# A change to a kernel

A Trainium2 kernel in raw Bass. Each change is traced through the code before it is run; then its result is given, and at the end why.

## The inputs

From the reference program:

~~~python
D_MODEL = 1024
BATCH = 1
SEQ = 512
DEPTH = 2
CHUNK = 64
Q_BLOCK = 128
N_MIXERS = 2
N_A = (DEPTH + 1) // 2
N_B = DEPTH // 2
MLA_HEADS = 8
MLA_NOPE = 128
MLA_ROPE = 64
MLA_V = 128
MLA_Q_RANK = 384
MLA_KV_RANK = 256
MLA_IN = MLA_Q_RANK + MLA_KV_RANK + MLA_ROPE
ROPE_THETA = 10000.0
DIFF_HEADS = 8
DIFF_HEAD_DIM = 64
DIFF_V = 2 * DIFF_HEAD_DIM
DIFF_IN = 3 * DIFF_HEADS * 2 * DIFF_HEAD_DIM
D_FF = -(-8 * D_MODEL // (3 * 256)) * 256
ALPHA = (2 * DEPTH) ** 0.25
BETA = (8 * DEPTH) ** -0.25
LN_EPS = 1e-5
RMS_EPS = 1e-6
NEG_BIG = -1e30
N_EVEN = (DEPTH + 1) // 2
N_ODD = DEPTH // 2
D_A = D_MODEL // 2
A_CONV = 3
D_B = D_MODEL // 2
POOL_WINDOWS = (2, 4, 8, 16)
POOL_GROUPS = len(POOL_WINDOWS)
POOL_GC = D_B // POOL_GROUPS
EV_IN = 3 * D_A + D_B
EV_MIX = D_A + D_B
D_C = D_MODEL // 2
HEAD_DIM = 64
H_C = D_C // HEAD_DIM
D_D = D_MODEL // 2
D_CONV = 31
OD_IN = 3 * D_C + H_C + 2 * D_D
OD_MIX = D_C + D_D
D_FF_2 = int(math.ceil((8 * D_MODEL / 3) / 256) * 256)
def setup_inputs(seed=0):
    out = dict(first_inputs(seed))
    for name, value in second_inputs(seed + 1).items():
        if name != "x":
            out[name + "_2"] = value
    return out
def setup_inputs(seed=0):
    import zlib
    import numpy as np
    out = dict(_drawn_inputs(seed))
    spreads = {}
    factors = {'mla_g_q': 8.0,
     'mla_g_kv': 8.0,
     'diff_lam_k1': 8.0,
     'diff_lam_q2': 8.0,
     'diff_g_sub': 23.6,
     'od_forget_b_2': 39.016,
     'od_dw_b_2': 8.0,
     'od_cn_g_2': 6.058,
     'od_cn_b_2': 8.0,
     'ev_pool_scale_2': 3.378}
    for name, (base, spread) in spreads.items():
        noise = np.random.default_rng([zlib.crc32(name.encode()), seed]).standard_normal(out[name].shape)
        drawn = base * np.exp(spread * noise) if base else spread * noise
        out[name] = __import__('jax').numpy.asarray(drawn.astype(out[name].dtype))
    for name, factor in factors.items():
        out[name] = (out[name] * factor).astype(out[name].dtype)
    return out
~~~

## The kernel

This version passes the check below. Parts that the changes do not touch are left out, as marked.

~~~python
import math
from contextlib import ExitStack, contextmanager
import concourse.bass as bass
import numpy as np
from concourse import mybir
F32 = mybir.dt.float32
F32R = mybir.dt.float32r
ALU = mybir.AluOpType
ACT = mybir.ActivationFunctionType
P = 128
S = 512
NB = S // P
D = 1024
KD = D // P
D_FF = 2816
HID = (12, 10)
QR, KVR = 384, 256
ROPE, NOPE = 64, 128
SLOT = 3072
# ... lines 20 to 25 stand in the diff
HD_SCALE = 64 ** -0.5
LAMBDA_INIT = 0.8 - 0.6 * math.exp(-0.3)
TAPS = 31
COUNTS = (D, D // 2, QR, KVR, P)
WINDOWS = (2, 4, 8, 16)
PADC, PADW = TAPS - 1, 16
PCOL, _n = {}, 0
for _name, _w in (("ln_g", 64), ("ln_b", 64), ("g_c", 5), ("g_sub", 1), ("conv_w", 12), ("pool_s", 4),
                  ("dw_w", 4 * TAPS), ("dw_b", 4), ("cn_g", 4), ("cn_b", 4), ("lam", 4), ("f_b", 1)):
    PCOL[_name] = _n
    _n += _w
NPAR = _n
CCOL, _n = {}, 0
for _name, _w in (("ident", P), ("dist", S), ("causal", P), ("invcnt", 64), ("slopes", 8)):
    CCOL[_name] = _n
    _n += _w
NCON = _n
RCOL = {"cos": 0, "sin": S, "mask": 2 * S}
OUT3 = (3072, 3072, 2048)
STREAM = (
# ... lines 46 to 53 stand in the diff
LATENTS = 5
SHIFT_FROM = 4
# ... lines 56 to 62 left out
class Count:
    def __init__(self):
        self.n, self.reg, self.slope = 0, None, 0
    def at(self, d=0):
        v = self.n + d
        return v if self.reg is None else self.reg * self.slope + v
    def add(self, k=1):
        self.n += k
@contextmanager
def counted_loop(eng, trips, slopes):
    start = {c: c.n for c in slopes}
    with eng.Fori(0, trips) as it:
        for c, k in slopes.items():
            c.reg, c.slope = it, k
        yield it
    for c, k in slopes.items():
        assert c.n - start[c] == k, (c.n - start[c], k)
        c.n, c.reg = start[c] + trips * k, None
def build(nc, xT, par, con, rcon, w, outT):
    ctx = ExitStack()
    with ctx:
        def sb(name, shape, dt=F32, stack=ctx):
            return stack.enter_context(nc.sbuf_tensor(name, shape, dt))
        def sem(name):
            return ctx.enter_context(nc.semaphore(name))
        raw = [sb(f"raw{i}", [P, SLOT]) for i in range(2)]
        whi = [sb(f"whi{i}", [P, SLOT], F32R) for i in range(2)]
        wlo = [sb(f"wlo{i}", [P, SLOT], F32R) for i in range(2)]
        X = sb("X", [P, KD, S])
        XH = sb("XH", [P, KD, S], F32R)
        XL = sb("XL", [P, KD, S], F32R)
        parm = sb("parm", [P, NPAR])
        cons = sb("cons", [P, NCON])
        ones = sb("ones", [P, P])
        inverse = sb("inverse", [P, len(COUNTS)])
# ... lines 98 to 103 stand in the diff
        gsub = sb("gsub", [P, 1])
        lam = sb("lam", [P, 8])
        spare = sb("spare", [1, 8])
        ident = cons[:, CCOL["ident"]:CCOL["ident"] + P]
        dist = cons[:, CCOL["dist"]:CCOL["dist"] + S]
        causal = cons[:, CCOL["causal"]:CCOL["causal"] + P]
        def pcol(name, i=0):
            return parm[:, PCOL[name] + i:PCOL[name] + i + 1]
        ph = ExitStack()
        HH = sb("HH", [P, HID[0], S], F32R, ph)
        HL = sb("HL", [P, HID[0], S], F32R, ph)
        sil = [sb(f"sil{i}", [P, S], F32, ph) for i in range(2)]
        hf = [sb(f"hf{i}", [P, S], F32, ph) for i in range(2)]
# ... lines 117 to 125 left out
                a["Y"] = sb(f"{tag}Y", [P, KD, S], F32, ph)
# ... lines 127 to 153 left out
        EY = sb("EY", [P, KD, S], F32, ph)
        ec = sb("ec", [P, S], F32, ph)
        ez = sb("ez", [P, 2 + S], F32, ph)
        eu = [sb(f"eu{i}", [P, PADW + S], F32, ph) for i in range(3)]
        EP = sb("EP", [P, 4, S], F32, ph)
        EPH = sb("EPH", [P, 4, S], F32R, ph)
        EPL = sb("EPL", [P, 4, S], F32R, ph)
# ... lines 161 to 163 left out
        lfz, lfa, lfe, lfu, lfl, lfd, lfi, lfr = (sb(f"lf{n}", [8, S], F32, lf_stack) for n in "zaeuldir")
        lf_stack.close()
        FO = attention_buffers(ph, "f", 1, True)
        fQ = [sb(f"fQ{i}", [P, S], F32, ph) for i in range(2)]
        fK = [sb(f"fK{i}", [P, S], F32, ph) for i in range(2)]
        fV = [sb(f"fV{i}", [P, NB, P], F32, ph) for i in range(2)]
        fVT = sb("fVT", [P, S], F32, ph)
        fB = [sb(f"fB{m}", [P, S], F32, ph) for m in range(2)]
        fBD = [sb(f"fBD{m}", [P, NB, P], F32, ph) for m in range(2)]
        fz = [sb(f"fz{i}", [P, PADC + S], F32, ph) for i in range(4)]
        fsig = sb("fsig", [P, S], F32, ph)
        cum = sb("cum", [8, S], F32, ph)
        ph.close()
        bank = [ctx.enter_context(nc.psum_tensor(f"bank{i}", [P, S], F32)) for i in range(8)]
        par_in = sem("par_in")
# ... lines 179 to 184 stand in the diff
        gate_done = sem("gate_done")
        aux_done = sem("aux_done")
        aux_free = sem("aux_free")
        exp_done = sem("exp_done")
        p_ready = sem("p_ready")
        src_ready = sem("src_ready")
        act_hi = sem("act_hi")
        act_lo = sem("act_lo")
        x_final = sem("x_final")
        norm_in = sem("norm_in")
        norm_out = sem("norm_out")
        var_ready = sem("var_ready")
        root_ready = sem("root_ready")
        latent_lo = sem("latent_lo")
        first_in = [sem(f"first_in{k}") for k in range(KD)]
        first_hi = sem("first_hi")
        first_lo = sem("first_lo")
        x_split = sem("x_split")
        rope_ready = sem("rope_ready")
        cum_ready = sem("cum_ready")
        mem_ready = sem("mem_ready")
        small_dve = sem("small_dve")
        small_act = sem("small_act")
        small_pe = sem("small_pe")
        step = sem("step")
        stored = sem("stored")
        block = ctx.enter_context(nc.Block())
        @block.sync
        def _(sp):
            chunk = 3 * P
            for k in range(KD):
# ... lines 216 to 218 left out
                if k == 1:
                    sp.dma_start(raw[1][:, 0:3072], w["mla_in"][1]).then_inc(raw_ready[1], 16)
            sp.dma_start(parm[:], par).then_inc(par_in, 16)
            sp.dma_start(cons[:], con).then_inc(par_in, 16)
            sp.dma_start(rtab[:], rcon).then_inc(par_in, 16)
            unit = Count()
            unit.add(2)
            def load(src, size):
                s = unit.n % 2
                if unit.n >= 2:
                    sp.wait_ge(lo_ready, unit.at(-1))
                sp.dma_start(raw[s][:, 0:size], src).then_inc(raw_ready[s], 16)
# ... lines 231 to 251 left out
        def _(act):
            unit, tiles, srcs, auxf, gates, small = (Count() for _ in range(6))
            def split_w(size):
                s = unit.n % 2
                arrived = unit.n // 2 * 16 + 16 * s
                if unit.reg is not None:
                    arrived = unit.reg * 16 + arrived
                act.wait_ge(raw_ready[s], arrived)
                if unit.n >= 2:
                    act.wait_ge(w_used, unit.at(-1))
                act.copy(whi[s][:, 0:size], raw[s][:, 0:size]).then_inc(hi_ready, 1)
                unit.add()
            def split_x(dst, src):
                act.wait_ge(src_ready, srcs.at(1))
                act.copy(dst, src).then_inc(act_hi, 1)
                srcs.add()
            def split_at(dst, src, sem_, value):
                act.wait_ge(sem_, value)
                act.copy(dst, src).then_inc(act_hi, 1)
            def scale_shift(j, norm):
                g, b = pcol("ln_g", KD * norm + j), pcol("ln_b", KD * norm + j)
                act.wait_ge(src_ready, srcs.at(1))
                if norm != LAST_NORM:
                    act.activation(XH[:, j, :], X[:, j, :], ACT.Identity, bias=b, scale=g).then_inc(act_hi, 1)
                act.activation(X[:, j, :], X[:, j, :], ACT.Identity, bias=b, scale=g).then_inc(x_final, 1)
                srcs.add()
            def layer_norm(norm):
                for j in range(KD):
                    scale_shift(j, norm)
# ... lines 281 to 288 stand in the diff
                            act.wait_ge(tile_free, tiles.at(-2))
                        act.activation(sil[i][:], bank[2 * i][:], ACT.Silu).then_inc(gate_done, 1)
                        gates.add()
# ... lines 292 to 300 stand in the diff
                        if u < 3:
                            split_w(256 * n)
                        elif half == 0:
                            split_w(2048)
# ... lines 305 to 312 stand in the diff
            for k in range(KD):
                act.wait_ge(first_in[k], 32)
                act.copy(whi[0][:, k * chunk:(k + 1) * chunk], raw[0][:, k * chunk:(k + 1) * chunk])\
                   .then_inc(first_hi if k < KD - 1 else hi_ready, 1)
# ... lines 317 to 335 left out
            tiles.add(8)
            auxf.add(2)
# ... lines 338 to 345 stand in the diff
                    if j > 0:
                        auxf.add()
# ... lines 348 to 359 left out
            auxf.add()
            def diff_head(s, first, last):
# ... lines 362 to 368 stand in the diff
                    if last:
                        for k in ((0, 1), (2, 3), (4, 5), (6,))[j]:
                            split_x(XH[:, k, :], DF["Y"][:, k, :])
# ... lines 372 to 381 left out
            split_x(XH[:, 7, :], DF["Y"][:, 7, :])
            out_projection(2048)
# ... lines 384 to 404 stand in the diff
            act.activation(lfa[:], lfz[:], ACT.Abs).then_inc(small_act, 1)
            small.add()
            act.wait_ge(small_act, small.at())
            act.activation(lfe[:], lfa[:], ACT.Exp, scale=-1.0).then_inc(small_act, 1)
# ... lines 409 to 422 stand in the diff
            for g in range(4):
# ... lines 424 to 430 stand in the diff
                    if j == 5:
# ... lines 432 to 441 left out
            for i in range(4):
                act.wait_ge(src_ready, srcs.at(1))
                srcs.add()
                act.activation(FO["Y"][:, 4 + i, :], FO["Y"][:, 4 + i, :], ACT.Silu, bias=pcol("cn_b", i),
                               scale=pcol("cn_g", i)).then_inc(small_act, 1)
                small.add()
                split_at(XH[:, 4 + i, :], FO["Y"][:, 4 + i, :], small_act, small.at())
            out_projection(2048)
            layer_norm(5)
            ffn(0)
# ... lines 452 to 463 stand in the diff
                pool.tensor_tensor(dst, src, hi.bitcast(F32), ALU.subtract).then_inc(act_lo, 1)
                his.add()
            finals, vars_ = Count(), Count()
            def inverse_root():
                vars_.add()
                pool.wait_ge(var_ready, vars_.at())
                pool.tensor_tensor(root[:], st[:, 2 * NB:3 * NB], neg_half[:], ALU.pow).then_inc(root_ready, 1)
            def layer_norm(split=True):
                inverse_root()
                for j in range(KD if split else 0):
                    pool.wait_ge(x_final, finals.at(1))
                    pool.tensor_tensor(XL[:, j, :], X[:, j, :], XH[:, j, :].bitcast(F32), ALU.subtract).then_inc(act_lo, 1)
                    finals.add()
                    his.add()
# ... lines 478 to 487 stand in the diff
                        split_w(2048 if j < n - 1 else 256 * n)
                        split_x(HL[:, j, :], hf[j % 2][:], HH[:, j, :])
                    for u in range(4):
                        if u < 3:
                            split_w(256 * n)
                        elif half == 0:
                            split_w(2048)
                        elif next_size:
                            split_w(next_size)
# ... lines 497 to 501 left out
            for k in range(KD):
# ... lines 503 to 505 left out
                else:
                    pool.wait_ge(hi_ready, 1)
# ... lines 508 to 513 stand in the diff
            inverse_root()
            his.add(5)
# ... lines 516 to 527 stand in the diff
            ffn(3072)
# ... lines 529 to 535 stand in the diff
                split_w(3072)
            for j in range(6):
# ... lines 538 to 543 stand in the diff
            out_projection(2048)
# ... lines 545 to 570 stand in the diff
            out_projection(2048)
            layer_norm()
            ffn(0)
            layer_norm(split=False)
        @block.tensor
        def _(pe):
            unit, tiles, los, aux, ins_, roots, probs = (Count() for _ in range(7))
            last = {b: 0 for b in range(4, 8)}
            fresh = [False]
            def begin_unit():
                pe.wait_ge(lo_ready, unit.at(1))
                s = unit.n % 2
                fresh[0] = unit.n > 0
                unit.add()
                return s
            def product(out, s, off, xh, xl, start, stop):
                ins = pe.matmul(out, whi[s][:, off:off + P], xh, start=start, stop=False)
                if fresh[0]:
                    ins.then_inc(w_used, 1)
# ... lines 590 to 592 left out
            def claim(lag):
                if tiles.n >= lag:
                    pe.wait_ge(tile_free, tiles.at(1 - lag))
            def tile(s, b, offs, xh, xl, lag=4, wait_x=False):
                claim(lag)
                for k, off in enumerate(offs):
                    if wait_x:
                        pe.wait_ge(act_lo, los.at(k + 1))
                    ins = product(bank[b][:], s, off, xh[:, k, :], xl[:, k, :], k == 0, k == len(offs) - 1)
                ins.then_inc(tile_done, 1)
                tiles.add()
            def begin_together():
                s = begin_unit()
                pe.wait_ge(tile_free, tiles.at())
                return s
            def together(s, nt, ks, depth=KD):
                for k in ks:
                    pe.wait_ge(act_hi, los.at(k + 1 + LATENTS))
                    for which in (whi, wlo):
                        for t in range(nt):
                            ins = pe.matmul(bank[t][:], which[s][:, (k * nt + t) * P:(k * nt + t + 1) * P], XH[:, k, :],
                                            start=k == 0 and which is whi, stop=False)
                            if fresh[0]:
                                ins.then_inc(w_used, 1)
                                fresh[0] = False
                    pe.wait_ge(act_lo, los.at(k + 1))
                    for t in range(nt):
                        ins = pe.matmul(bank[t][:], whi[s][:, (k * nt + t) * P:(k * nt + t + 1) * P], XL[:, k, :],
                                        start=False, stop=k == depth - 1)
                        if k == depth - 1:
                            ins.then_inc(tile_done, 1)
                if ks and ks[-1] == depth - 1:
                    tiles.add(nt)
                    los.add(depth)
            def unit_tiles(nt, b0, xh=XH, xl=XL, depth=KD):
                s = begin_unit()
                for t in range(nt):
                    tile(s, (b0 + t) % 4, [(k * nt + t) * P for k in range(depth)], xh, xl)
            def out_projection(s, ks):
                together(s, 3, ks)
                s = begin_unit()
                for t in range(3):
                    tile(s, (3, 0, 1)[t], [(k * 3 + t) * P for k in range(KD)], XH, XL)
                    if t == 0:
                        first_mean()
                unit_tiles(2, 2)
# ... lines 639 to 659 left out
            def layer_norm(T=X, n=KD):
                from_dve()
                if T is not X:
                    from_dve()
                column_sums(7, 0, sq[0], n * P)
                column_sums(7, NB, sq[1], n * P).then_inc(norm_out, 1)
                if T is X:
                    pe.wait_ge(tile_free, tiles.at())
                column_sums(5, 0, T[:, n - 1, :], n * P)
                if T is X:
                    from_dve()
                column_sums(5, NB, sqt, n * P).then_inc(norm_out, 1)
                spread_root(6)
                from_dve()
                spread(7, st[:, 3 * NB:4 * NB])
# ... lines 675 to 677 left out
            def ffn():
                for half in range(2):
                    n = HID[half]
                    if half == 0:
                        s = begin_together()
                        together(s, 2, range(KD))
                        unit_tiles(2, 2)
                        trips = (n - 2) // 2
                    else:
                        trips = n // 2
                    with counted_loop(pe, trips, {unit: 2, tiles: 4}):
                        unit_tiles(2, 0)
                        unit_tiles(2, 2)
                    def down_unit(j, wait_x=False):
                        s = begin_unit()
                        for t in range(2):
                            tile(s, 2 * j + t, [(k * 2 + t) * P for k in range(n)], HH, HL, wait_x=wait_x and t == 0)
                    for u in range(4):
                        down_unit(u % 2, u == 0)
                        if half == 1 and u == 1:
                            first_mean()
                    los.add(n)
# ... lines 700 to 772 left out
            for p in range(4):
# ... lines 774 to 777 left out
                for j in range(8):
# ... lines 779 to 782 left out
                    half = slice(64 * m, 64 * m + 64)
# ... lines 784 to 810 left out
            def diff_head(i, first, last_one):
# ... lines 812 to 815 left out
                for j in range(4):
                    n = (j + 1) * P
                    for m in range(2):
                        half = slice(64 * m, 64 * m + 64)
# ... lines 820 to 865 left out
            for i in range(4):
                pe.wait_ge(act_lo, los.at(i + 1))
                claim(4)
                product(bank[i][:], s, i * P, EPH[:, i, :], EPL[:, i, :], True, True).then_inc(tile_done, 1)
                tiles.add()
            los.add(4)
            out_projection(begin_together(), range(KD))
# ... lines 873 to 886 stand in the diff
                if g == 0:
# ... lines 888 to 894 left out
                pe.wait_ge(tile_free, tiles.at())
                s = begin_unit()
                for j in range(8):
                    m, qb = j // 4, j % 4
                    b, n = 4 + j % 2, (qb + 1) * P
                    half = slice(64 * m, 64 * m + 64)
# ... lines 901 to 926 left out
        def _(dve):
            tiles, aux, los, steps, exps, gates, outs, roots, smalls = (Count() for _ in range(9))
            def link(ins):
                ins.then_inc(step, 1)
                steps.add()
                dve.wait_ge(step, steps.at())
            def take(op, n=1):
                dve.wait_ge(tile_done, tiles.at(n))
                op().then_inc(tile_free, n)
                tiles.add(n)
# ... lines 937 to 940 left out
            def copy_tile(dst, b):
                take(lambda: dve.tensor_copy(dst, bank[b][:]))
# ... lines 943 to 947 left out
            def accumulate(T, j, n):
# ... lines 949 to 951 left out
                elif j < n - 1:
                    dve.tensor_tensor(sqt[:], x, x, ALU.mult).then_inc(step, 1)
# ... lines 954 to 964 left out
                else:
                    dve.tensor_tensor(sqt[:], x, x, ALU.mult).then_inc(norm_in, 1)
            def normalise_tiles(T, n, done):
# ... lines 968 to 977 left out
                dve.scalar_tensor_tensor(nmr, mean, -1.0, root[:], ALU.mult, ALU.mult).then_inc(norm_in, 1)
                def mul(j):
                    dve.tensor_tensor(T[:, j, :], T[:, j, :], bank[6][:], ALU.mult).then_inc(step, 1)
# ... lines 981 to 985 left out
                for j in range(n):
                    if j > 0 and j + 1 < n:
# ... lines 988 to 996 stand in the diff
                roots.add()
            def residual(scale):
                for j in range(KD):
# ... lines 1000 to 1008 left out
                    else:
                        link(dve.scalar_tensor_tensor(x, x, scale, shift[:], ALU.mult, ALU.add))
                        take(lambda: dve.tensor_tensor(x, x, bank[b][:], ALU.add))
                        dve.wait_ge(tile_free, tiles.at())
                        accumulate(X, j, KD)
            def out_projection():
                residual(ALPHA)
            def ffn():
                for half in range(2):
                    n = HID[half]
                    with counted_loop(dve, n // 2, {tiles: 4, gates: 2, los: 2}):
                        for i in range(2):
                            dve.wait_ge(gate_done, gates.at(1))
                            dve.wait_ge(act_lo, los.at(-1))
                            take(lambda: dve.tensor_tensor(hf[i][:], sil[i][:], bank[2 * i + 1][:], ALU.mult), 2)
                            gates.add()
                            los.add()
                    if half == 0:
                        for j in range(KD):
                            take(lambda: dve.scalar_tensor_tensor(X[:, j, :], X[:, j, :], ALPHA, bank[j % 4][:], ALU.mult, ALU.add))
                    else:
                        residual(1.0)
# ... lines 1031 to 1039 left out
            def normalise(A, i, qb, col):
# ... lines 1041 to 1045 left out
                dve.tensor_scalar(row, row, A["rinv"][:, col:col + 1], None, ALU.mult).then_inc(p_ready, 1)
# ... lines 1047 to 1052 left out
            for k in range(KD):
                dve.wait_ge(first_in[k], 32)
                link(dve.tensor_copy(XH[:, k, :], X[:, k, :]))
                dve.tensor_tensor(XL[:, k, :], X[:, k, :], XH[:, k, :].bitcast(F32), ALU.subtract).then_inc(x_split, 1)
# ... lines 1057 to 1082 left out
            dve.wait_ge(tile_free, tiles.at())
# ... lines 1084 to 1087 left out
            dve.wait_ge(tile_free, tiles.at())
# ... lines 1089 to 1098 left out
            dve.wait_ge(tile_free, tiles.at())
            dve.tensor_tensor(KR[:], KR[:], rt[:], ALU.add).then_inc(rope_ready, 1)
            def mla_tile(i, t, ropes):
# ... lines 1102 to 1106 left out
                elif t == 3:
                    dve.wait_ge(rope_ready, ropes)
                    take(lambda: dve.tensor_tensor(rt[:], bank[b][:], sinT, ALU.mult))
                    dve.wait_ge(tile_free, tiles.at())
# ... lines 1111 to 1117 left out
            for p in range(4):
# ... lines 1119 to 1139 left out
                if p:
                    dve.wait_ge(act_lo, los.at(-1))
# ... lines 1142 to 1148 stand in the diff
            dve.wait_ge(small_act, smalls.at())
            link(dve.tensor_tensor(lam[:, 6:7], lam[:, 4:5], lam[:, 5:6], ALU.subtract))
            link(dve.tensor_scalar(lam[:, 7:8], lam[:, 6:7], LAMBDA_INIT, None, ALU.add))
            def scale_head(i, head):
# ... lines 1153 to 1155 left out
                dve.scalar_tensor_tensor(out, dO[i][:], gsub[:], bank[7][:], ALU.mult, ALU.mult).then_inc(src_ready, 1)
            def diff_head(i, h, first, last_one):
# ... lines 1158 to 1182 left out
                dve.tensor_tensor(sqt[:], dO[i][:], dO[i][:], ALU.mult).then_inc(norm_in, 1)
            def combine(j):
# ... lines 1185 to 1190 left out
                dve.scalar_tensor_tensor(p0, p0, DF["rinv"][:, c:c + 1], p1, ALU.mult, ALU.subtract).then_inc(p_ready, 1)
# ... lines 1192 to 1195 left out
            with counted_loop(dve, 3, {tiles: 6, aux: 28, steps: 18, exps: 16, outs: 4, roots: 2}) as it:
                diff_head(1, it * 2 + 1, False, False)
                diff_head(0, it * 2 + 2, False, False)
            diff_head(1, 7, False, True)
            mean_square_root(7, RMS_EPS)
# ... lines 1201 to 1215 stand in the diff
                dve.wait_ge(tile_free, tiles.at())
                take(lambda: dve.tensor_tensor(ez[:, 2:2 + S], bank[b + 1][:], ec[:], ALU.mult))
                dve.wait_ge(tile_free, tiles.at())
                y = EY[:, i, :]
                link(dve.tensor_scalar(y, ez[:, 0:S], conv_col(0, i), None, ALU.mult))
# ... lines 1221 to 1249 stand in the diff
            dve.wait_ge(small_dve, 2)
            link(dve.tensor_scalar(lfd[:], lfu[:], 1.0, None, ALU.subtract))
# ... lines 1252 to 1258 left out
            link(dve.tensor_tensor(lfi[:], lfi[:], lfe[:], ALU.mult))
            link(dve.tensor_tensor(lfr[:], lfr[:], lfi[:], ALU.add))
            link(dve.tensor_scalar(lfz[:], lfz[:], 0.0, None, ALU.min))
# ... lines 1262 to 1281 stand in the diff
                first = BIG
                if qb:
                    first = FO["negmax"][:, 2 + col:3 + col]
                    link(dve.tensor_tensor_reduce(
                        out=FO["L"][i][0][:, 0:n0], in0=bank[b][:, 0:n0], in1=fB[m][:, 0:n0], scale=-HD_SCALE, scalar=BIG,
                        op0=ALU.add, op1=ALU.min, accum_out=first))
                take_aux(lambda: dve.tensor_tensor_reduce(
                    out=FO["L"][i][0][:, n0:n0 + P], in0=bank[b][:, n0:n0 + P], in1=fBD[m][:, qb, :], scale=-HD_SCALE,
# ... lines 1290 to 1297 stand in the diff
                    take_aux(lambda: get_shift(5))
                    dve.wait_ge(aux_free, aux.at())
# ... lines 1300 to 1306 left out
                for j in range(8):
# ... lines 1308 to 1310 left out
                    for t in finished(ODD_SLOTS[j], (KD,) * 3) if g < 3 else ():
                        copy_tile((fQ[o], fK[o], fVT)[t][:], t)
                    if j == 5:
# ... lines 1314 to 1320 stand in the diff
                keep_transposed(FO, 3)
                if g < 3:
                    keep_values(fV[o])
                take_aux(lambda: dve.tensor_copy(FO["Y"][64:P, g, :], bank[7][64:P, :]))
                if g:
                    link(dve.tensor_tensor(C[:, g, :], C[:, g, :], shift[:], ALU.add))
                    accumulate(C, g, 4)
# ... lines 1328 to 1334 stand in the diff
    f = lambda a: np.asarray(a)
    def ktiles(m):
        return m.reshape(m.shape[0] // P, P, m.shape[1]).transpose(1, 0, 2)
    def unit(m, size=None):
# ... lines 1339 to 1344 left out
    win = f(inp["mla_w_in"])[0]
# ... lines 1346 to 1359 left out
    for i, (gu, down) in enumerate(ffns):
        g = gu.reshape(KD, P, 2, D_FF // P, P).transpose(3, 1, 0, 2, 4)
        w[f"ffn{i}_gu"] = g.reshape(D_FF // P, P, 2048)
        for half, r0, n in ((0, 0, HID[0]), (1, HID[0], HID[1])):
            d = down[r0 * P:(r0 + n) * P]
            w[f"ffn{i}_d{half}"] = d.reshape(n, P, 4, 256).transpose(2, 1, 0, 3).reshape(4, P, n * 256)
    win = f(inp["diff_w_in"])[0].reshape(KD, P, 3, 8, P).transpose(3, 1, 0, 2, 4)
# ... lines 1367 to 1380 stand in the diff
    pad = lambda a: np.pad(f(a).reshape(-1, 1), ((0, P - f(a).size), (0, 0)))
    par = np.concatenate([
# ... lines 1383 to 1390 left out
def constants():
# ... lines 1392 to 1395 left out
    hidden = (x - (S - P)) // 64 > p // 64
    con[:, CCOL["dist"]:CCOL["dist"] + S] = np.where(hidden, 1e32, np.abs(p + (S - P) - x))
    con[:, CCOL["causal"]:CCOL["causal"] + P] = np.where(np.arange(P)[None, :] > p, NEG, 0.0)
    for g, win in enumerate(WINDOWS):
# ... lines 1400 to 1421 left out
~~~

## The check

Each version is built for the chip and then run in the instruction-level simulator with its race detector on. The run must end, and the outputs must be finite and agree with the reference within bounds. A version can fail by a data race, a semaphore race, a deadlock, NaN or inf, wrong values, a read of memory that it has not written, or a refusal by the build. The simulator fills memory that was never written with NaN and refuses most reads of bytes that still belong to an earlier tile. The race detector takes semaphore waits and drains, with what follows from them, as order. Queue order serves between TensorE's matmuls and transposes, except in the row-tile case below; on another engine it does not order a compute instruction's write after an earlier compute instruction's read, whatever the distance. It also counts as data races, when nothing orders them, two engines on one PSUM bank and 32-partition quadrant, reads included; two matmuls from different row tiles of one tiling mode into one bank and quadrant; and two Pool instructions in which different Q7 cores both read or both write the same 16 partitions, the cores being counted from each operand's start partition. A wait on an engine's compute instruction covers its earlier compute instructions. Most reads of SBUF or PSUM bytes last written under another tensor's name are refused, padding included.

## Change 1, to the kernel above

~~~diff
--- before.py
+++ after.py
@@ -20,6 +20,7 @@
 ALPHA = 4.0 ** 0.25
 LN_EPS, RMS_EPS = 1e-5, 1e-6
 NEG = -1e30
+GLU_BANKS = ((0, 1), (3, 0), (1, 2), (3, 0))
 LAST_NORM = 7
 BIG = 3.0e38
 MLA_SCALE = (NOPE + ROPE) ** -0.5
@@ -46,8 +47,12 @@
     ("mla_in", (3072, 3072, 1024)), ("mla_pair", (2560,) * 4), ("mla_o", OUT3), ("ffn0", None),
     ("diff_in", (3072,) * 8), ("diff_o", OUT3), ("ffn1", None),
     ("ev_in", (2048,) * 8), ("ev_pool", (512,)), ("ev_o", OUT3), ("ffn2", None),
-    ("od_f", (1024,)), ("od_conv", (2048,) * 4), ("od_in", (3072,) * 4), ("od_o", OUT3), ("ffn3", None),
+    ("od_glu0", (2048,)), ("od_f", (1024,)), ("od_glu", (2048,) * 3), ("od_in", (3072,) * 4), ("od_o", OUT3), ("ffn3", None),
 )
+FIRST_UNIT, _n = {}, 0
+for _name, _sizes in STREAM:
+    FIRST_UNIT[_name] = _n
+    _n += sum(HID) + 8 if _sizes is None else len(_sizes)
 OUT_MLA = ((0,), (), (1,), (2,), (3,), (4,), (), (5,), (6,), (7,))
 OUT_DIFF = ((), (0, 1), (2,), (3, 4), (5,), (6, 7))
 OUT_ODD = ((), (0,), (), (1,), (2,), (), (), (), (), (3, 4, 5, 6, 7))
@@ -98,6 +103,7 @@
         neg_half = sb("neg_half", [P, NB])
         sq = [sb(f"sq{i}", [P, S]) for i in range(2)]
         shift = sb("shift", [P, S])
+        relay = sb("relay", [1, 1])
         sqt = sb("sqt", [P, S])
         st = sb("st", [P, 4 * NB])
         root = sb("root", [P, NB])
@@ -179,6 +185,7 @@
         raw_ready = [sem(f"raw_ready{i}") for i in range(2)]
         hi_ready = sem("hi_ready")
         lo_ready = sem("lo_ready")
+        dve_split = sem("dve_split")
         w_used = sem("w_used")
         tile_done = sem("tile_done")
         tile_free = sem("tile_free")
@@ -281,8 +288,11 @@
             def ffn(next_size):
                 for half in range(2):
                     n = HID[half]
-                    def gu_unit(size, hidden):
-                        split_w(size)
+                    def gu_unit(size, hidden, by_dve=False):
+                        if by_dve:
+                            unit.add()
+                        else:
+                            split_w(size)
                         i = gates.n % 2
                         act.wait_ge(tile_done, tiles.at(1))
                         if gates.n >= 2:
@@ -292,9 +302,12 @@
                         tiles.add(2)
                         act.wait_ge(tile_free, tiles.at())
                         act.copy(hidden, hf[i][:]).then_inc(act_hi, 1)
-                    with counted_loop(act, (n - 2) // 2, {unit: 2, gates: 2, tiles: 4}) as it:
+                    peeled = 2 if half == 0 else 0
+                    for j in range(peeled):
+                        gu_unit(2048, HH[:, j, :], j == 0)
+                    with counted_loop(act, (n - 2 - peeled) // 2, {unit: 2, gates: 2, tiles: 4}) as it:
                         for j in range(2):
-                            gu_unit(2048, HH[:, bass.ds(it * 2 + j, 1), :].rearrange("p o n -> p (o n)"))
+                            gu_unit(2048, HH[:, bass.ds(it * 2 + (peeled + j), 1), :].rearrange("p o n -> p (o n)"))
                     for j in range(n - 2, n):
                         gu_unit(2048 if j < n - 1 else 256 * n, HH[:, j, :])
                     for u in range(4):
@@ -305,8 +318,8 @@
                         elif next_size:
                             split_w(next_size)
                         tiles.add(2)
-            def out_projection(next_size):
-                for size in (OUT3[1], OUT3[2], next_size):
+            def out_projection(next_size, begun=True):
+                for size in (OUT3[2], next_size) if begun else (OUT3[1], OUT3[2], next_size):
                     split_w(size)
                 tiles.add(8)
             chunk = 3 * P
@@ -338,8 +351,8 @@
             for p in range(4):
                 for j in range(8):
                     exp_rows(ML, j % 2, 0, j % 4, j % 2)
-                    if j == 1 and p < 3:
-                        split_w(2560 if p < 2 else OUT3[0])
+                    if j == 1:
+                        split_w((2560, 2560, OUT3[0], OUT3[1])[p])
                     if j == 5:
                         auxf.add()
                         split_at(XH[:, 2 * p, :], sq[0][:], aux_free, auxf.at())
@@ -362,7 +375,7 @@
                 for j in range(4):
                     for m in range(2):
                         exp_rows(DF, j % 2, m, j, 2 * (j % 2) + m)
-                    if j == 0 and not last:
+                    if j == 0:
                         split_w(3072)
                     if j > 0:
                         auxf.add()
@@ -384,21 +397,32 @@
             layer_norm(1)
             ffn(2048)
             layer_norm(3)
-            for u in range(8):
+            unit.add()
+            for u in range(1, 8):
                 split_w(2048 if u < 7 else 512)
-                tiles.add(2)
-            for j in range(4):
-                split_x(EPH[:, j, :], EP[:, j, :])
+                if u == 3:
+                    for j in range(4):
+                        split_x(EPH[:, j, :], EP[:, j, :])
+            tiles.add(16)
+            split_w(OUT3[0])
             for j in range(4):
                 split_at(XH[:, j, :], EY[:, j, :], tile_free, tiles.at())
-            split_w(OUT3[0])
             for j in range(4):
                 split_at(XH[:, 4 + j, :], EY[:, 4 + j, :], tile_free, tiles.at(j + 1))
             tiles.add(4)
-            out_projection(2048)
+            out_projection(2048, False)
             layer_norm(4)
-            ffn(1024)
+            ffn(2048)
             layer_norm(6)
+            def sigmoid(i):
+                act.wait_ge(tile_done, tiles.at(2))
+                if i:
+                    act.wait_ge(tile_free, tiles.at())
+                act.activation(fsig[:], bank[GLU_BANKS[i][1]][:], ACT.Sigmoid).then_inc(gate_done, 1)
+                gates.add()
+                tiles.add(2)
+            split_w(1024)
+            sigmoid(0)
             split_w(2048)
             tiles.add(1)
             act.wait_ge(tile_free, tiles.at())
@@ -409,14 +433,9 @@
             act.wait_ge(small_dve, 2)
             act.activation(lfl[:], lfu[:], ACT.Ln).then_inc(small_act, 1)
             small.add(2)
-            for i in range(4):
+            for i in range(1, 4):
                 split_w(2048 if i < 3 else 3072)
-                act.wait_ge(tile_done, tiles.at(2))
-                if i:
-                    act.wait_ge(tile_free, tiles.at())
-                act.activation(fsig[:], bank[(2 * i + 1) % 4][:], ACT.Sigmoid).then_inc(gate_done, 1)
-                gates.add()
-                tiles.add(2)
+                sigmoid(i)
             split_w(3072)
             tiles.add(3)
             auxf.add()
@@ -424,7 +443,7 @@
                 auxf.add(3 if g == 1 else 2)
                 for j in range(8):
                     exp_rows(FO, j % 2, 0, j % 4, j % 2)
-                    if j == 1 and g < 3:
+                    if j == 1:
                         split_w(3072)
                     if g == 3 and j < 3:
                         split_at(XH[:, j, :], FO["Y"][:, j, :], tile_free, tiles.at())
@@ -452,12 +471,19 @@
             layer_norm(7)
         @block.gpsimd
         def _(pool):
-            unit, his = Count(), Count()
+            unit, his, whis = Count(), Count(), Count()
             def split_w(size):
                 s = unit.n % 2
-                pool.wait_ge(hi_ready, unit.at(1))
+                pool.wait_ge(hi_ready, whis.at(1))
                 pool.tensor_tensor(wlo[s][:, 0:size], raw[s][:, 0:size], whi[s][:, 0:size].bitcast(F32),
                                    ALU.subtract).then_inc(lo_ready, 1)
+                unit.add()
+                whis.add()
+            relayed = Count()
+            def relay_split():
+                relayed.add()
+                pool.wait_ge(dve_split, relayed.at())
+                pool.memset(relay[:], 0.0).then_inc(lo_ready, 1)
                 unit.add()
             def split_x(dst, src, hi):
                 pool.wait_ge(act_hi, his.at(1))
@@ -478,10 +504,17 @@
             def ffn(next_size):
                 for half in range(2):
                     n = HID[half]
-                    with counted_loop(pool, (n - 2) // 2, {unit: 2, his: 2}) as it:
+                    peeled = 2 if half == 0 else 0
+                    for j in range(peeled):
+                        if j == 0:
+                            relay_split()
+                        else:
+                            split_w(2048)
+                        split_x(HL[:, j, :], hf[j][:], HH[:, j, :])
+                    with counted_loop(pool, (n - 2 - peeled) // 2, {unit: 2, whis: 2, his: 2}) as it:
                         for j in range(2):
                             split_w(2048)
-                            t = bass.ds(j + it * 2, 1)
+                            t = bass.ds(it * 2 + (peeled + j), 1)
                             split_x(HL[:, t, :].rearrange("p o n -> p (o n)"), hf[j][:],
                                     HH[:, t, :].rearrange("p o n -> p (o n)"))
                     for j in range(n - 2, n):
@@ -508,6 +541,7 @@
                 pool.tensor_tensor(wlo[0][:, part], raw[0][:, part], whi[0][:, part].bitcast(F32), ALU.subtract)\
                     .then_inc(first_lo if k < KD - 1 else lo_ready, 1)
             unit.add()
+            whis.add()
             split_w(3072)
             split_w(1024)
             inverse_root()
@@ -516,12 +550,11 @@
             split_w(2560)
             split_w(2560)
             for p in range(4):
-                if p < 3:
-                    split_w(2560 if p < 2 else OUT3[0])
+                split_w((2560, 2560, OUT3[0], OUT3[1])[p])
                 for m in range(2):
                     split_x(XL[:, 2 * p + m, :], sq[m][:], XH[:, 2 * p + m, :])
-            def out_projection(next_size):
-                for size in (OUT3[1], OUT3[2], next_size):
+            def out_projection(next_size, begun=True):
+                for size in (OUT3[2], next_size) if begun else (OUT3[1], OUT3[2], next_size):
                     split_w(size)
             out_projection(2048)
             layer_norm()
@@ -529,7 +562,7 @@
             layer_norm()
             split_w(3072)
             split_w(3072)
-            with counted_loop(pool, 3, {unit: 2, vars_: 2}):
+            with counted_loop(pool, 3, {unit: 2, whis: 2, vars_: 2}):
                 inverse_root()
                 split_w(3072)
                 inverse_root()
@@ -538,6 +571,7 @@
                 split_x(XL[:, j, :], DF["Y"][:, j, :], XH[:, j, :])
                 if j == 1:
                     inverse_root()
+                    split_w(OUT3[1])
             split_x(XL[:, 6, :], DF["Y"][:, 6, :], XH[:, 6, :])
             inverse_root()
             split_x(XL[:, 7, :], DF["Y"][:, 7, :], XH[:, 7, :])
@@ -545,26 +579,28 @@
             layer_norm()
             ffn(2048)
             layer_norm()
-            for u in range(8):
+            relay_split()
+            for u in range(1, 8):
                 split_w(2048 if u < 7 else 512)
-            for j in range(4):
-                split_x(EPL[:, j, :], EP[:, j, :], EPH[:, j, :])
+                if u == 3:
+                    for j in range(4):
+                        split_x(EPL[:, j, :], EP[:, j, :], EPH[:, j, :])
+            split_w(OUT3[0])
             for j in range(KD):
-                if j == 4:
-                    split_w(OUT3[0])
                 split_x(XL[:, j, :], EY[:, j, :], XH[:, j, :])
-            out_projection(2048)
-            layer_norm()
-            ffn(1024)
-            layer_norm()
-            split_w(2048)
-            for i in range(4):
-                split_w(2048 if i < 3 else 3072)
-            split_w(3072)
-            for g in range(3):
+            out_projection(2048, False)
+            layer_norm()
+            ffn(2048)
+            layer_norm()
+            split_w(1024)
+            for i in range(3):
+                split_w(2048)
+            for i in range(5):
                 split_w(3072)
-            for j in range(4):
+            for j in range(3):
                 split_x(XL[:, j, :], FO["Y"][:, j, :], XH[:, j, :])
+            split_w(OUT3[1])
+            split_x(XL[:, 3, :], FO["Y"][:, 3, :], XH[:, 3, :])
             inverse_root()
             for j in range(4, KD):
                 split_x(XL[:, j, :], FO["Y"][:, j, :], XH[:, j, :])
@@ -873,14 +909,11 @@
             layer_norm()
             ffn()
             layer_norm()
-            together(begin_together(), 1, range(KD))
-            pe.wait_ge(tile_free, tiles.at())
-            for i in range(4):
-                unit_tiles(2, 2 * i % 4)
-            pe.wait_ge(tile_free, tiles.at())
-            s = begin_unit()
-            for t in range(3):
-                tile(s, t, [(k * 3 + t) * P for k in range(KD)], XH, XL, 3)
+            together(begin_together(), 2, range(KD))
+            unit_tiles(1, 2)
+            for i in range(1, 4):
+                unit_tiles(2, GLU_BANKS[i][0])
+            unit_tiles(3, 1)
             transposes(6, fVT, NB, tile_free, tiles.at())
             for g in range(4):
                 i = g % 2
@@ -988,9 +1021,18 @@
                         mul(j + 1)
                     dve.wait_ge(step, steps.at(-1 if j + 1 < n else 0))
                     dve.tensor_tensor(T[:, j, :], T[:, j, :], bank[7][:], ALU.add).then_inc(done, 1)
-            def layer_norm():
+            def split_unit(u, size):
+                s = u % 2
+                dve.wait_ge(raw_ready[s], u // 2 * 16 + 16 * s)
+                dve.wait_ge(w_used, u - 1)
+                link(dve.tensor_copy(whi[s][:, 0:size], raw[s][:, 0:size]))
+                dve.tensor_tensor(wlo[s][:, 0:size], raw[s][:, 0:size], whi[s][:, 0:size].bitcast(F32),
+                                  ALU.subtract).then_inc(dve_split, 1)
+            def layer_norm(next_phase=None):
                 normalise_tiles(X, KD, src_ready)
                 los.add(KD)
+                if next_phase:
+                    split_unit(FIRST_UNIT[next_phase] + 1, 2048)
             def mean_square_root(b, eps):
                 from_pe()
                 dve.tensor_scalar(st[:, 2 * NB:3 * NB], bank[b][:, 0:NB], eps, None, ALU.add).then_inc(var_ready, 1)
@@ -1142,7 +1184,7 @@
                 take_aux(lambda: dve.tensor_copy(sq[1][:], bank[7][:]))
                 los.add()
             out_projection()
-            layer_norm()
+            layer_norm("ffn0")
             ffn()
             layer_norm()
             smalls.add()
@@ -1201,15 +1243,28 @@
             scale_head(1, 7)
             los.add(KD)
             out_projection()
-            layer_norm()
+            layer_norm("ffn1")
             ffn()
-            layer_norm()
+            layer_norm("ev_in")
             dve.memset(ez[:, 0:2], 0.0)
             for u in eu:
                 dve.memset(u[:, 0:PADW], 0.0)
             pooled = LATENTS + 5 * KD
             def conv_col(k, i):
                 return pcol("conv_w", 4 * k + i)
+            for i in range(4):
+                if i:
+                    dve.wait_ge(src_ready, pooled + i)
+                take(lambda: dve.tensor_copy(eu[0][:, PADW:], bank[i][:]))
+                dve.wait_ge(tile_free, tiles.at())
+                src = eu[0]
+                for d in range(i + 1):
+                    dst = eu[1 + d % 2]
+                    link(dve.tensor_tensor(dst[:, PADW:], src[:, PADW:], src[:, PADW - 2 ** d:PADW - 2 ** d + S], ALU.add))
+                    src = dst
+                link(dve.scalar_tensor_tensor(EP[:, i, PADW:], src[:, 2 * PADW:], 1.0 / WINDOWS[i], eu[0][:, 2 * PADW:], ALU.mult, ALU.subtract))
+                link(dve.tensor_tensor(EP[:, i, 0:PADW], src[:, PADW:2 * PADW], cons[:, CCOL["invcnt"] + 16 * i:CCOL["invcnt"] + 16 * i + 16], ALU.mult))
+                dve.tensor_tensor(EP[:, i, 0:PADW], EP[:, i, 0:PADW], eu[0][:, PADW:2 * PADW], ALU.subtract).then_inc(src_ready, 1)
             for i in range(4):
                 b = 2 * i % 4
                 copy_tile(ec[:], b)
@@ -1221,29 +1276,35 @@
                 for k in (1, 2):
                     link(dve.scalar_tensor_tensor(y, ez[:, k:k + S], conv_col(k, i), y, ALU.mult, ALU.add))
             for i in range(4):
-                b = 2 * i % 4
-                take(lambda: dve.tensor_tensor(EY[:, i, :], bank[b][:], EY[:, i, :], ALU.mult))
-                if i:
-                    dve.wait_ge(src_ready, pooled + i)
-                take(lambda: dve.tensor_copy(eu[0][:, PADW:], bank[b + 1][:]))
-                dve.wait_ge(tile_free, tiles.at())
-                src = eu[0]
-                for d in range(i + 1):
-                    dst = eu[1 + d % 2]
-                    link(dve.tensor_tensor(dst[:, PADW:], src[:, PADW:], src[:, PADW - 2 ** d:PADW - 2 ** d + S], ALU.add))
-                    src = dst
-                link(dve.scalar_tensor_tensor(EP[:, i, PADW:], src[:, 2 * PADW:], 1.0 / WINDOWS[i], eu[0][:, 2 * PADW:], ALU.mult, ALU.subtract))
-                link(dve.tensor_tensor(EP[:, i, 0:PADW], src[:, PADW:2 * PADW], cons[:, CCOL["invcnt"] + 16 * i:CCOL["invcnt"] + 16 * i + 16], ALU.mult))
-                dve.tensor_tensor(EP[:, i, 0:PADW], EP[:, i, 0:PADW], eu[0][:, PADW:2 * PADW], ALU.subtract).then_inc(src_ready, 1)
+                take(lambda: dve.tensor_tensor(EY[:, i, :], bank[i][:], EY[:, i, :], ALU.mult))
             los.add(4)
             for i in range(4):
                 take(lambda: dve.tensor_scalar(EY[:, 4 + i, :], bank[i][:], pcol("pool_s", i), None, ALU.mult))
             los.add(KD)
             out_projection()
-            layer_norm()
+            layer_norm("ffn2")
             ffn()
             layer_norm()
-            take(lambda: dve.tensor_scalar(lfz[:], bank[0][0:8, :], parm[0:8, PCOL["f_b"]:PCOL["f_b"] + 1], None, ALU.add))
+            for i in range(4):
+                dve.memset(fz[i][:, 0:PADC], 0.0)
+            def glu(i):
+                dve.wait_ge(gate_done, gates.at(1))
+                gates.add()
+                take(lambda: dve.tensor_tensor(fz[i][:, PADC:], fsig[:], bank[GLU_BANKS[i][0]][:], ALU.mult), 2)
+                dve.wait_ge(tile_free, tiles.at())
+            tapped = [0] * 4
+            def taps(i, n):
+                y = FO["Y"][:, 4 + i, :]
+                for k in range(tapped[i], tapped[i] + n):
+                    wk = pcol("dw_w", 4 * k + i)
+                    if k == 0:
+                        link(dve.tensor_scalar(y, fz[i][:, 0:S], wk, pcol("dw_b", i), ALU.mult, ALU.add))
+                    else:
+                        link(dve.scalar_tensor_tensor(y, fz[i][:, k:k + S], wk, y, ALU.mult, ALU.add))
+                tapped[i] += n
+            glu(0)
+            taps(0, 7)
+            take(lambda: dve.tensor_scalar(lfz[:], bank[2][0:8, :], parm[0:8, PCOL["f_b"]:PCOL["f_b"] + 1], None, ALU.add))
             smalls.add(2)
             dve.wait_ge(small_act, smalls.at())
             dve.tensor_scalar(lfu[:], lfe[:], 1.0, None, ALU.add).then_inc(small_dve, 1)
@@ -1262,20 +1323,13 @@
             link(dve.tensor_tensor(lfz[:], lfz[:], lfr[:], ALU.subtract))
             link(dve.memset(lfd[:], 0.0))
             dve.tensor_tensor_scan(cum[:], lfz[:], lfd[:], 0.0, ALU.add, ALU.add).then_inc(cum_ready, 1)
-            for i in range(4):
-                dve.memset(fz[i][:, 0:PADC], 0.0)
-            for i in range(4):
-                dve.wait_ge(gate_done, gates.at(1))
-                gates.add()
-                take(lambda: dve.tensor_tensor(fz[i][:, PADC:], fsig[:], bank[2 * i % 4][:], ALU.mult), 2)
-            def taps(i, first, n):
-                y = FO["Y"][:, 4 + i, :]
-                for k in range(first, first + n):
-                    wk = pcol("dw_w", 4 * k + i)
-                    if k == 0:
-                        link(dve.tensor_scalar(y, fz[i][:, 0:S], wk, pcol("dw_b", i), ALU.mult, ALU.add))
-                    else:
-                        link(dve.scalar_tensor_tensor(y, fz[i][:, k:k + S], wk, y, ALU.mult, ALU.add))
+            glu(1)
+            taps(0, 7)
+            taps(1, 7)
+            glu(2)
+            taps(1, 7)
+            taps(2, 7)
+            glu(3)
             def forget_logits(i, m, qb, col, b):
                 n0 = qb * P
                 dve.wait_ge(aux_done, aux.at(1))
@@ -1290,8 +1344,10 @@
                     scalar=first, op0=ALU.add, op1=ALU.min, accum_out=FO["negmax"][:, col:col + 1]))
             C = FO["Y"][:, 4:8, :]
             for t in range(3):
-                copy_tile((fQ[0], fK[0], fVT)[t][:], t)
+                taps(*((2, 7), (3, 8), (3, 7))[t])
+                copy_tile((fQ[0], fK[0], fVT)[t][:], 1 + t)
             keep_values(fV[0])
+            left = [TAPS - n for n in tapped]
             for g in range(4):
                 o = (g + 1) % 2
                 if g == 1:
@@ -1314,7 +1370,7 @@
                         take_aux(lambda: dve.tensor_copy(FO["Y"][0:64, g, :], bank[7][0:64, :]))
                     if j > 0:
                         keep_transposed(FO, (j - 1) % 4)
-                    taps(g, 4 * j, min(4, TAPS - 4 * j))
+                    taps(g, left[g] * (j + 1) // 8 - left[g] * j // 8)
                 normalise(FO, 1, 3, 1)
                 for t in finished(ODD_SLOTS[8], (KD,) * 3) if g < 3 else ():
                     copy_tile((fQ[o], fK[o], fVT)[t][:], t)
@@ -1328,7 +1384,7 @@
             normalise_tiles(C, 4, src_ready)
             los.add(KD)
             out_projection()
-            layer_norm()
+            layer_norm("ffn3")
             ffn()
             layer_norm()
 def host_layout(inp):
@@ -1367,14 +1423,15 @@
     w["diff_in"] = win.reshape(8, P, 3072)
     w["diff_o"] = out3(f(inp["diff_w_o"])[0])
     win = f(inp["ev_w_in_2"])[0].reshape(KD, P, 4, 4, P)
+    u, b = (win[:, :, i].reshape(KD, P, 2, 2, P).transpose(2, 1, 0, 3, 4).reshape(2, P, 2048) for i in (3, 0))
     cv = win[:, :, 1:3].transpose(3, 1, 0, 2, 4).reshape(4, P, 2048)
-    bu = win[:, :, 0::3].transpose(3, 1, 0, 2, 4).reshape(4, P, 2048)
-    w["ev_in"] = np.concatenate([cv, bu])
+    w["ev_in"] = np.concatenate([u, cv, b])
     w["ev_pool"] = f(inp["ev_pool_w_2"])[0].transpose(1, 0, 2).reshape(1, P, 512)
     w["ev_o"] = out3(f(inp["ev_w_out_2"])[0])
     win = f(inp["od_w_in_2"])[0]
     w["od_f"] = unit(win[:, 1536:1664])[None]
-    w["od_conv"] = win[:, 1544:2568].reshape(KD, P, 2, 4, P).transpose(3, 1, 0, 2, 4).reshape(4, P, 2048)
+    glu = win[:, 1544:2568].reshape(KD, P, 2, 4, P).transpose(3, 1, 0, 2, 4).reshape(4, P, 2048)
+    w["od_glu0"], w["od_glu"] = glu[0:1], glu[1:]
     w["od_in"] = win[:, 0:1536].reshape(KD, P, 3, 4, P).transpose(3, 1, 0, 2, 4).reshape(4, P, 3072)
     w["od_o"] = out3(f(inp["od_w_out_2"])[0])
     cols = lambda a: f(a).reshape(-1, P).T
~~~

### Trace

1. Hunks in order.
- `GLU_BANKS`, reordered `STREAM` odd phase, new `FIRST_UNIT`; new `relay` [1,1], new semaphore `dve_split`.
- Act `ffn`: two gate units peeled in half 0, the first one not split by Act. `out_projection` begins at OUT3[2] when `begun`.
- Act MLA: a split at p=3, j=1. Act `diff_head`: a split at j=0 also when `last`. Act even phase: `unit.add()`, EPH splits at u=3, OUT3[0] moved. Act odd phase: `sigmoid` helper, `od_f` after the first GLU unit, a split at g=3, j=1.
- Pool: `whis` counts hi_ready, `relay_split` bumps lo_ready, and its splits mirror Act's.
- PE odd phase: units and banks change to `GLU_BANKS`, then `unit_tiles(3, 1)`.
- DVE: `split_unit` writes whi and wlo; pooling precedes the convolution; `glu` and `taps` are interleaved.
- Host: weight order for ev_in and od_glu.

2. Unit numbers. mla_in 0–2, mla_pair 3–6, mla_o 7–9, ffn0 10–39 (22+8), diff_in 40–47, diff_o 48–50, ffn1 51–80, ev_in 81–88, ev_pool 89, ev_o 90–92, ffn2 93–122, od_glu0 123, od_f 124, od_glu 125–127, od_in 128–131, od_o 132–134, ffn3 135 on. `split_unit` gets 11, 52, 82, 94 and 136. Act skips exactly these with `unit.add()`: at ffn0, `out_projection(2048)` has split 10, so the peeled j=0 is 11.

3. Does the DVE wait for the right load of unit 11? s=1 and the value is 11//2*16+16 = 96. Units 1, 3, 5, 7, 9, 11 each add 16 to `raw_ready[1]`, giving 96. For 52, s=0: 26*16 = 416, from units 2, 4, …, 52, since unit 0 arrives through `first_in`. The count is right.

4. Can the DVE overwrite whi[1] or wlo[1] while PE still reads unit 9? `dve.wait_ge(w_used, u - 1)` asks for 10. Unit 0 gives no increment (`fresh = [False]` still holds), so 10 is reached by unit 10's first matmul. The Trainium skill states that matmuls start and complete in program order, so unit 9 is over. Pool's old reads of whi[1] precede lo_ready, which PE awaited. Unit 10's own requirements, XH from `normalise_tiles` and free tiles, are issued by the DVE before this wait, so no cycle arises here.

5. Does unit 11 reach PE in order? The copy is linked through `step`, the subtract increments `dve_split`, and Pool's `pool.wait_ge(dve_split, relayed.at())` precedes the memset that increments lo_ready. SP's reload of raw[1] waits on lo_ready, hence on the DVE's reads. There are five relays (ffn0, ffn1, ev_in, ffn2, ffn3) and five named `layer_norm` calls. hi_ready skips the same five, and `whis` counts only real `split_w` calls plus unit 0. A memset of [1,1] in SBUF at partition 0 is legal for Pool.

6. Peeled loop: half 0 has n=12, indices 0 and 1 by hand, (12-2-2)/2 = 4 trips giving 2..9, then 10 and 11. Half 1 keeps (10-2)/2 = 4 trips. Parity of sil and hf is preserved. Between consecutive gate units of a half, the `gates.n >= 2` wait asks only for tile_free counts already awaited before the previous hidden copy.

7. MLA, p=3, j=1: Act splits unit 8 and waits `w_used` >= 7, the first matmul of mla_o's first unit. `OUT_MLA` begins with `(0,)`, and XH[:,0] was written by Act in p=0 through `split_at(XH[:, 2 * p, :], ...)`. Nothing it needs from Act lies behind this wait. The interleaving lines on PE are left out; what is printed shows no cycle.

8. Diff, last head. Question: can Act's new split proceed? Act's loop now reads `if j == 0:` / `split_w(3072)`, then `if j > 0: auxf.add()`, then `if last: for k in ((0, 1), (2, 3), (4, 5), (6,))[j]: split_x(XH[:, k, :], DF["Y"][:, k, :])`. Which unit is it? Pool does 41 and 42, then three trips of two, 43–48, then `split_w(OUT3[1])` as 49; `out_projection(2048)` now takes 50 and 51. Act's last-head split is therefore unit 49.

9. `split_w` for unit 49 waits `act.wait_ge(w_used, unit.at(-1))`, which is 48. From step 4, w_used reaches 48 only when the first matmul of unit 48 completes. Unit 48 is diff_o's first unit, run by `together` over `OUT_DIFF = ((), (0, 1), (2,), ...)`. The first entry is empty and issues no matmul; the second starts at k=0 with `pe.wait_ge(act_hi, los.at(k + 1 + LATENTS))`.

10. Who supplies that act_hi? Could an earlier increment satisfy it? Pool's `his.add(5)` accounts for the five latent hi splits without an act_lo; every other split raises both. PE's `los` gained 8 when the first diff_in unit consumed norm 1's XH. So `los.at(6)` is the first hi split after norm 1, and that is XH[:,0] from DF["Y"], in Act's last-head j=0 pass. XH still holds the diff_in input until unit 47 is projected, so no earlier write exists. Even with some diff_head lines on PE left out, every output-projection matmul needs an XH tile of DF["Y"], and all eight are split after this `split_w` on Act.

11. Hand run: Act finishes exp_rows for head 7, j=0, m=0 and 1, then waits for w_used >= 48. w_used stands at 47, from head 7's projection. PE reaches unit 48's k=0 and waits for act_hi, raised only by `split_x(XH[:, 0, :], ...)` behind Act's wait. Pool waits in `split_x(XL[:, 0, :], ...)` for the same act_hi. The ACT queue is strict FIFO by the Trainium skill, so the later copy cannot pass. Previously `and not last` kept this split out, and OUT3[1] was split in `out_projection`, after XH[:,7]. The cycle is closed and schedule-independent.

12. Contrast, odd phase: at g=3 the split of unit 133 comes at j=1, needing unit 132's first matmul. `OUT_ODD[1]` is `(0,)`, and Act's `if g == 3 and j < 3: split_at(XH[:, j, :], ...)` has already issued XH[:,0] at j=0. That split does not have the diff fault.

13. Remaining places. Even phase: the u tiles come first on banks 0–3, matching `u` before `cv` on the host. Odd phase: GLU on (0,1), forget gate in bank 2, then (3,0), (1,2), (3,0), and QKV in 1, 2, 3 agree between PE's `unit_tiles` and the DVE's banks. Tap totals: by the start of heads 7, 14, 14 and 15 are done, and `left` supplies the rest to 31. All of this lies beyond the stall.

14. Weighing: the steps before diff hold on the printed lines, and no earlier race or wrong read was found. The last diff head blocks Act on w_used >= 48 while PE awaits an act_hi that Act would give afterwards. It is certain on every schedule, so the forecast is a deadlock in the diff phase.

Verdict before the run: it deadlocks (chance of passing: 4 in 100).

### Result

The version deadlocked.

~~~text
DeadlockException: Deadlock detected!
simulate(): machine quiescent with 76 timeline(s) still parked — deadlock:
  core 0 I-1132: parked on SemWait { wait: SyncWait { sync_type: semaphore, id: 106, ant_name: Some("w_used"), wait_mode: sem_ge_imm, wait_value: Some(48), wait_reg: None }, receive_overhead_ns: 8 }
  core 0 I-11630: parked on SemWait { wait: SyncWait { sync_type: semaphore, id: 110, ant_name: Some("aux_done"), wait_mode: sem_ge_imm, wait_value: Some(184), wait_reg: None }, receive_overhead_ns: 7 }
[cut]
~~~

## Trying a fix

Steps 8 to 11 found this fault: the message's w_used wait for 48 is Act's split of unit 49 at j=0 of the last diff head, ahead of XH[:, 0]. The aux_done wait for 184 is likely a follower; the rest is cut. The split must follow XH[:, 0].

~~~diff
--- before.py
+++ after.py
@@ -376,5 +376,5 @@
                     for m in range(2):
                         exp_rows(DF, j % 2, m, j, 2 * (j % 2) + m)
-                    if j == 0:
+                    if j == (1 if last else 0):
                         split_w(3072)
                     if j > 0:
~~~

In the last head Act now gives XH tiles 0 and 1 at j=0 and splits unit 49 at j=1, the order of Pool's XL tiles 0 and 1 and then `split_w(OUT3[1])`. Unit 48 can start, and unit counts stay. PE's left-out slot order is a small risk, since the odd phase has the same shape. Larger is what the stall hid: early taps write FO["Y"] before the lf buffers, which may share bytes, are done. Chance of passing: 77 in 100.

The patched version passed the check.

The patched version passed, which confirms that moving the split of unit 49 to j=1 of the last diff head removes the cycle in the simulator; it was not run on a chip. The patch cures the fault and gives up one pass of lead on that split. The slot order on PE and the bytes shared by `FO["Y"]` and the lf buffers were guesses at left-out lines; the run raised neither.

## Why change 1 failed

Rule, from the code: an engine must not wait for a matmul whose operand it supplies later in its own queue. The Trainium skill calls ScalarE's queue strict FIFO, so a chip would hang too.

The trace in hindsight. The forecast was right, by the real cause; steps 8 to 11 decided it.

Step 13 is false in "By the start of heads 7, 14, 14 and 15 are done": `taps(0, 7)` runs twice, after `glu(0)` and after `glu(1)`, so the counts are 14, 14, 14 and 15. `left` still completes 31. Step 10 misnames the norm before diff_in: on Act `layer_norm(1)` follows diff's output projection, so the norm meant is an earlier one in left-out lines; the count is not changed by that. Step 4 is loose on XH: the DVE issues only the normalised X, and Act's `scale_shift` writes XH from it.

Step 13 on the even phase, step 7 on the MLA interleaving and step 10 on `los` rested on left-out PE lines. The patched version ran past all of these places in the simulator and passed.

To carry over. When a weight split is moved earlier to prefetch, find which matmul its buffer-free wait needs, and check that the same in-order engine has already issued every operand copy that matmul waits for, the last iteration included.
